# A change to a kernel

A Trainium2 kernel in Tile. Each change is traced through the code before it is run; then its result is given, and at the end why.

## The inputs

From the reference program:

~~~python
D_MODEL = 1024
BATCH = 1
SEQ = 1024
DEPTH = 1
HEAD_DIM = 64
ROPE_THETA = 10000.0
EPS = 1e-6
ATTN_SCALE = HEAD_DIM ** -0.5
Q_BLOCK = 128
DSA_HEADS = 8
DSA_Q_RANK = 256
DSA_KV_RANK = 128
IDX_HEADS = 8
IDX_DIM = 64
IDX_SCALE = IDX_HEADS ** -0.5 * IDX_DIM ** -0.5
DSA_TOPK_MAX = 256
NSA_HEADS = 8
NSA_KV_HEADS = 2
NSA_GROUP = NSA_HEADS // NSA_KV_HEADS
CMP_BLOCK = 32
CMP_STRIDE = 16
SLC_BLOCK = 64
SLC_COUNT = 16
WINDOW = 512
FORCE_BONUS = 1e4
MIX_WIDTH = DSA_HEADS * HEAD_DIM + NSA_HEADS * HEAD_DIM
IN_SIZES = (DSA_Q_RANK, DSA_KV_RANK, IDX_DIM, IDX_HEADS,
            NSA_HEADS * HEAD_DIM, 3 * 2 * NSA_KV_HEADS * HEAD_DIM, NSA_HEADS * 3)
IN_WIDTH = sum(IN_SIZES)
MEM_LEN = 256
XATTN_HEADS = 4
XATTN_HEAD_DIM = 128
D_FF = 4 * D_MODEL
kernel_name = "hybrid_dsa_nsa_memory_block"
~~~

The reference program's inputs, by name, type and shape:

~~~text
x: float32 [1, 1024, 1024]
mem: float32 [1, 256, 1024]
norm1_g: float32 [1, 1024]
w_in: float32 [1, 1024, 1760]
dsa_cq_g: float32 [1, 256]
dsa_ckv_g: float32 [1, 128]
w_dsa_uq: float32 [1, 256, 512]
w_dsa_ukv: float32 [1, 128, 128]
w_idx_q: float32 [1, 256, 512]
idx_k_ln_g: float32 [1, 64]
idx_k_ln_b: float32 [1, 64]
dsa_qn_g: float32 [1, 64]
dsa_kn_g: float32 [1, 64]
nsa_cmp_pe: float32 [1, 2, 32, 64]
w_nsa_cmp: float32 [1, 2, 32, 64, 64]
nsa_qn_g: float32 [1, 64]
nsa_kn_g: float32 [1, 3, 64]
w_out: float32 [1, 1024, 1024]
norm2_g: float32 [1, 1024]
mem_norm_g: float32 [1, 1024]
w_xq: float32 [1, 1024, 512]
w_xk: float32 [1, 1024, 512]
w_xv: float32 [1, 1024, 512]
xq_norm_g: float32 [1, 128]
xk_norm_g: float32 [1, 128]
w_xo: float32 [1, 512, 1024]
norm3_g: float32 [1, 1024]
w_ff_in: float32 [1, 1024, 4096]
w_ff_out: float32 [1, 4096, 1024]
~~~

## The kernel

This version passes the check below. Parts that the changes do not touch are left out, as marked.

~~~python
import math
from contextlib import ExitStack, contextmanager
import numpy as np
import concourse.bass as bass
import concourse.tile as tile
from concourse import mybir
F32 = mybir.dt.float32
F32R = mybir.dt.float32r
BF16 = mybir.dt.bfloat16
U32 = mybir.dt.uint32
I32 = mybir.dt.int32
I16 = mybir.dt.int16
U16 = mybir.dt.uint16
AF = mybir.ActivationFunctionType
ALU = mybir.AluOpType
AX = mybir.AxisListType
BF = mybir.dt.np(BF16)
PSUM = bass.MemoryType.PSUM
DRAM = bass.MemoryType.DRAM
P = 128
L = 1024
DM = 1024
NT = L // P
PARTS = ((0, 4), (4, 4))
EPS = 1e-6
BIG = 1e30
TOPK = 256
IDX_SCALE = 8 ** -0.5 * 64 ** -0.5
XSCALE = 128 ** -0.5
NCMP = 63
KG = 2
NS = 4
G = 3
RINGS = {
    "p1": {"x4": 4, "st": 2, "relu": 4, "wraw": 4, "whi": 6, "wlo": 6, "c8": 4, "c4": 2, "kraw": 5},
    "p2": {"x4": 3, "relu": 3, "wlo": 4, "c8": 3, "c4": 1, "kraw": 4},
    "dn": {"b4": 4, "h": 12, "relu": 4, "wraw": 2, "whi": 4, "wlo": 4},
    "res": {"b4": 4, "g": 2},
    "d2": {"b4": 4, "xo": 2, "h": 8, "relu": 4, "wraw": 6, "whi": 8, "wlo": 8},
    "d4": {"w": 2, "hh": 10, "hl": 10},
    "d3": {"h": 12, "relu": 2, "wraw": 3, "whi": 9, "wlo": 9},
}
PSUMS = {"p1": {"D": 4, "M": 3, "C": 1}, "main": {"S": 2, "PT": 2, "PV": 1, "D": 2, "M": 1}}
TAGS = {"p1": ("D", "M", "C"), "p2": ("D", "M", "D"), "dn": ("D", "M"), "d2": ("S", "PT"), "d3": ("D", "M")}
PLAN_HEAD = ("ag", "av")
PLAN_MAIN = ("ag",)
PLAN_TAIL = ("av",)
SLC, WIN, DSA, IDX = 0, 2, 4, 5
CF = 64
CMP_WITH = (WIN, SLC)
_INS = ["x", "mem", "w_dsa_ukv", "w_ff_out", "norm2_g", "mem_norm_g", "xk_norm_g", "norm3_g"]
def shape_constants():
    half = 32
    inv = (10000.0 ** (-(np.arange(half, dtype=np.float32) / np.float32(half)).astype(np.float64))).astype(np.float32)
    ang = (np.arange(L, dtype=np.float32)[:, None] * inv[None, :]).astype(np.float64)
    cos, sin = np.cos(ang).astype(np.float32), np.sin(ang).astype(np.float32)
    c2 = np.concatenate([cos, cos], 1)
    s2 = np.concatenate([-sin, sin], 1)
    end = np.minimum(np.arange(64) * 16 + 31, L - 1)
    i = np.arange(P)
    masks = np.zeros((P, 640), np.float32)
    masks[:, :128] = np.where(i[None, :] > i[:, None], 0.0, BIG)
    masks[:, 512:] = np.where(i[None, :] <= i[:, None], 0.0, BIG)
    tt = np.arange(L).reshape(NT, P)
    n = np.arange(64)
    cm = np.where((n[None, None, :] * 16 + 31 <= tt[:, :, None]) & (n < NCMP), 0.0, BIG).astype(np.float32)
    return {
        "c_ident": np.eye(P, dtype=np.float32),
        "c_trig": np.ascontiguousarray(np.concatenate([cos, s2], 1).reshape(NT, P, 96).transpose(1, 0, 2)),
        "c_ctab": np.tile(np.stack([c2[end], s2[end]], 1), (2, 1, 1)),
        "c_masks": masks.astype(BF),
        "c_cmask": np.ascontiguousarray(cm.transpose(1, 0, 2)).astype(BF),
    }
W_IN_CHUNKS = {4: [(968, 256)], 0: [(0, 256)], 1: [(256, 200), (1736, 24)], 5: [(1224, 256)], 6: [(1480, 256)],
               2: [(456, 256)], 3: [(712, 256)]}
TILED = ("w_out", "w_xq", "w_xk", "w_xv", "w_xo", "w_dsa_uq", "w_idx_q", "w_ff_in")
ROWS = ("dsa_cq_g", "dsa_ckv_g", "nsa_kn_g1", "nsa_kn_g1", "nsa_kn_g2", "nsa_kn_g2", "dsa_kn_g", "idx_k_ln_g", "idx_k_ln_b",
        "dsa_qn_g", "nsa_qn_g", "nsa_kn_g0", "xq_norm_g")
# ... lines 79 to 94 left out
TC_ARGS = {"schedule_with_timeline_sim": True}
PACES = (1.5, 1.35, 1.35, 1.75, 1.75)
REST = 70.0
def drain(gen):
    for _ in gen:
        pass
# ... lines 101 to 114 left out
def until_first(ga, ta, gb, tb):
    da = db = 0.0
    while True:
        if da * tb <= db * ta:
            w = next(ga, None)
            if w is None:
                return
            da += w
        else:
            db += next(gb, None) or tb
        yield
# ... lines 126 to 130 left out
        held = part > len(projected)
# ... lines 132 to 151 left out
def chain(*gens):
    for x in gens:
        yield from x
def alternate(*streams):
    streams = list(streams)
    i = 0
    while streams:
        i %= len(streams)
        w = next(streams[i], None)
        if w is None:
            streams.pop(i)
        else:
            i += 1
            yield w
def take(gen, amount):
    done = 0.0
    while done < amount:
        w = next(gen, None)
        if w is None:
            return
        done += w
        yield w
def build(nc, tc, I, C, out):
    v, s, g, te = nc.vector, nc.scalar, nc.gpsimd, nc.tensor
    ctx = ExitStack()
    W = {n: I[n][0] for n in I}
    cst = ctx.enter_context(tc.tile_pool(name="cst", bufs=1))
    dr = ctx.enter_context(tc.tile_pool(name="dr", bufs=1, space=DRAM))
    psum = {"pool": None, "n": None}
    at_pool = tc.tile_pool(name="at", bufs=1, side="right", reuse_waits="tile")
    at = at_pool.__enter__()
    sp_pool = tc.tile_pool(name="sp", bufs=1, side="right", reuse_waits="tile")
    srow = sp_pool.__enter__()
    pre_pool = tc.tile_pool(name="pre", bufs=1, reuse_waits="tile")
    pre = pre_pool.__enter__()
    p1_pool, p1_psum = tc.tile_pool(name="p1", bufs=1, reuse_waits="tile"), tc.tile_pool(name="ps1", bufs=1, space=PSUM)
    p1 = p1_pool.__enter__()
    psum.update(pool=p1_psum.__enter__(), n=PSUMS["p1"])
    def pst(tag, shape):
        return psum["pool"].tile(shape, F32, tag=tag, name="ps" + tag, bufs=psum["n"][tag],
                                 padded_shape=[P, 512 // int(np.prod(shape[2:]))] + list(shape[2:]))
    def ring(pool, tag, shape, dt=F32):
        n = RINGS[pool.name if isinstance(pool.name, str) else "dn"][tag]
        return pool.tile(shape, dt, tag=tag, name=tag, bufs=n)
    def row(ap):
        return ap[None, :]
    def const(name, shape, pool=cst):
        t = pool.tile(shape, F32, tag=name, name=name)
        nc.sync.dma_start(t, C[name])
        return t
    def const16(name, shape):
        t = at.tile(shape, BF16, tag=name, name=name)
        nc.sync.dma_start(t, C[name])
        return t
    def rows_of(dst, o):
        nc.sync.dma_start(dst, C["rows"][:, o:o + dst.shape[-1]].to_broadcast(list(dst.shape)))
    def swap(x):
        return halves(x)[..., ::-1, :]
    def halves(x):
        if len(x.shape) == 2:
            return x.rearrange("p (j i) -> p j i", j=2)
        return x.rearrange("p h (j i) -> p h j i", j=2)
    def mm(o, a, b, start, stop):
        te.matmul(o, a, b, start=start, stop=stop)
    def small(pool, tag, w, dt=F32, bufs=2, p=P):
        return pool.tile([p, w], dt, tag=tag, name=tag, bufs=bufs)
    late = {}
    gains = {"norm1_g": at.tile([P, DM // P], F32, tag="g1", name="g1")}
    nc.scalar.dma_start(gains["norm1_g"], C["norm1_gT"])
    ident = cst.tile([P, P], F32, tag="c_ident", name="c_ident")
    r1 = at.tile([P, NT], F32, tag="r1", name="r1")
    consts = cst.tile([P, 2], F32, tag="consts", name="consts")
    mhalf, ones = consts[:, 0:1], consts[:, 1:2]
    v.memset(mhalf, -0.5)
    v.memset(ones, 1.0)
    def rsqrt_of(pool, ss, n, w, tag):
        ms = small(pool, tag + "ms", w)
        v.tensor_scalar(ms, ss, 1.0 / n, EPS, op0=ALU.mult, op1=ALU.add)
        r = small(pool, tag + "r", w)
        g.tensor_tensor(r, ms, mhalf[:, 0:1].to_broadcast([P, w]), op=ALU.pow)
        return r
    def split_ps(src, hi, lo, by=None):
        if by is None:
            late["round"] = s.activation(hi, src, AF.Copy).ins
            late["split"] = v.tensor_tensor(lo, src, hi, op=ALU.subtract).ins
        else:
            s.activation(hi, src, AF.Identity, scale=by)
            v.scalar_tensor_tensor(lo, src, by, hi, op0=ALU.mult, op1=ALU.subtract)
    def factor(pool, x_t, junk, r):
        s.activation(junk, x_t, AF.Square)
        part_ = small(pool, "nrd", P)
        v.tensor_reduce(part_, junk.rearrange("p k c -> p c k"), axis=AX.X, op=ALU.add)
        ss = pst("M", [P, 1])
        mm(ss, part_, ones, True, True)
        ms = small(pool, "nms", 1)
        v.tensor_scalar(ms, ss, 1.0 / DM, EPS, op0=ALU.mult, op1=ALU.add)
        g.tensor_tensor(r, ms, mhalf, op=ALU.pow)
    def split_x(x_t, xs):
        s.activation(xs[0], x_t, AF.Copy)
        v.tensor_tensor(xs[1], x_t, xs[0], op=ALU.subtract)
    plan = {"i": 0, "w": PLAN_MAIN}
    def split_w(raw, hi, lo, by=None, gain=None):
        h, l = by or plan["w"][plan["i"] % len(plan["w"])]
        plan["i"] += 0 if by else 1
        if gain is not None:
            for k in range(raw.shape[1]):
                s.activation(hi[:, k, :], raw[:, k, :], AF.Identity, scale=gain[:, k:k + 1])
            for k in range(raw.shape[1]):
                v.scalar_tensor_tensor(lo[:, k, :], raw[:, k, :], gain[:, k:k + 1], hi[:, k, :],
                                       op0=ALU.mult, op1=ALU.subtract)
            return
        if h == "a":
            s.activation(hi, raw, AF.Copy)
        elif h == "v":
            v.tensor_copy(hi, raw)
        else:
            g.tensor_scalar(hi, raw, 1.0, 1.0, op0=ALU.mult, op1=ALU.mult)
        (v if l == "v" else g).tensor_tensor(lo, raw, hi, op=ALU.subtract)
    def load_w(pool, shape, *srcs, gain=None):
        raw = ring(pool, "wraw", shape)
        for dst, src in srcs:
            nc.sync.dma_start(dst(raw), src)
        hi, lo = ring(pool, "whi", shape, F32R), ring(pool, "wlo", shape, F32R)
        split_w(raw, hi, lo, None, gain)
        return hi, lo
    made, behind = {}, []
    def keep_behind(n):
        while len(behind) > n:
            for dst, src in behind.pop(0):
                nc.sync.dma_start(dst, src.bitcast(F32))
    def keep_split(key, ws):
        kept = [dr.tile(list(w.shape), F32, tag=f"W{a}{key[0]}_{key[1]}", name=f"W{a}{key[0]}_{key[1]}") for a, w in enumerate(ws)]
        made[key] = kept
        behind.append(list(zip(kept, ws)))
        keep_behind(4)
    ORDER = {4: (0, 1), 0: (2, 0), 1: (1, 2), 5: (0, 1), 6: (2, 0), 2: (1, 2), 3: (1, 2)}
    def load_split(pool, chunk, h):
        where = ORDER[chunk][h]
        got = []
        for k in (2 * h, 2 * h + 1):
            srcs = made[chunk, k]
            if where == 0:
                both = pre.tile([P, 2, KG, 256], F32R, tag="w", name="w", bufs=2)
                ws = [both[:, a] for a in range(2)]
            elif where == 1:
                ws = [pre.tile(list(src.shape), F32R, tag="w1", name="w1", bufs=4) for src in srcs]
# ... lines 298 to 304 left out
    def load_whole(pool, shape, *srcs):
        wholes["i"] += 1
        if pool.name == "p2" and wholes["i"] % 2 == 0:
            raw = pre.tile(shape, F32, tag="w1", name="w1", bufs=4)
        else:
            raw = ring(pool, ("whi", "wlo")[wholes["i"] % 2], shape)
        for dst, src in srcs:
            nc.sync.dma_start(dst(raw), src)
        return [raw]
    turns = {"i": 0}
    banks = {}
    def bank(pool, shape):
        turns["i"] += 1
        tags = banks[pool.name]
        return pst(tags[turns["i"] % len(tags)], shape)
    def to_T(pool, x_t, xs, nk, tags=None):
        for c in range(0, nk, 4):
            m = min(4, nk - c)
            turns["i"] += 1
            tag = tags[turns["i"] % len(tags)] if tags else TAGS[pool.name][1]
            pt = pst(tag, [P, m, P])
            for j in range(m):
                te.transpose(pt[:, j, :], x_t[:, (c + j) * P:(c + j + 1) * P], ident)
            if len(xs) == 2:
                split_ps(pt, xs[0][:, c:c + m, :], xs[1][:, c:c + m, :])
            elif c % 8 == 0:
                s.activation(xs[0][:, c:c + m, :], pt, AF.Copy)
            else:
                v.tensor_copy(xs[0][:, c:c + m, :], pt)
    def norm_T2(pool, x_t, gb, xs, tags=None):
        ss = small(pool, "nss", 1)
        s.activation(xs[0], x_t.rearrange("p (k c) -> p k c", c=P), AF.Square, accum_out=ss)
        r = rsqrt_of(pool, ss, DM, 1, "n")
        for c in range(0, DM, 512):
            xn = ring(pool, "relu", [P, 512])
            v.scalar_tensor_tensor(xn, x_t[:, c:c + 512], r[:, 0:1], gb[c // 512], op0=ALU.mult, op1=ALU.mult)
            to_T(pool, xn, [x[:, c // P:c // P + 4] for x in xs], 4, tags)
    def tile_of(wsrc, k0, kn, parts, chunk=None):
        if chunk is not None:
            return C[f"{wsrc}{chunk}"][k0 // KG]
        (c0, n), = parts
        if isinstance(wsrc, str):
            return C[wsrc][c0 // n, k0 // KG]
        return wsrc[k0 * P:(k0 + kn) * P, c0:c0 + n].rearrange("(k p) n -> p k n", p=P)
    LAST_FIRST = (4, 5, 6, 7, 0, 1, 2, 3)
    def weights(pool, xs, nk, wsrc, parts, chunk=None, ks=None, gain=None):
        w = sum(n for _, n in parts)
        if chunk is not None and (chunk, 0) in made:
            for h in range(nk // KG // 2):
                yield from load_split(pool, chunk, h)
            return
        for k0 in (ks or range(nk))[::KG]:
            kn = min(KG, nk - k0)
            srcs = [(lambda r: r, tile_of(wsrc, k0, kn, parts, chunk))]
            by = None if gain is None else gain[:, k0:k0 + kn]
# ... lines 360 to 362 left out
            for k in range(kn):
                yield [x[:, k, :] for x in ws]
    def gemm(pool, xs, nk, nt, wsrc, chunks, consume, begun=None, keep=None, ks=None, gain=None):
        for ci, parts in enumerate(chunks):
            w = sum(n for _, n in parts)
            gr = begun[ci] if begun and ci < len(begun) else list(
                weights(pool, xs, nk, wsrc, parts, None if keep is None else keep + ci, ks, gain))
            for t in range(nt):
                pt = pst(TAGS[pool.name][0], [P, w])
                for i, k in enumerate(ks or range(nk)):
                    if len(xs) == 1:
                        mm(pt, xs[0](t, k), gr[i][0], i == 0, i == nk - 1)
                        continue
                    wh, wl = gr[i]
                    xh, xl = xs[0](t, k), xs[1](t, k)
                    mm(pt, xh, wh, i == 0, False)
                    mm(pt, xh, wl, False, False)
                    mm(pt, xl, wh, False, i == nk - 1)
                consume(ci, t, pt)
                yield nk * (5 - len(xs)) * w / 2400.0
    def row_by_row(pool, xs, nk, nt, wsrc, chunks, consume):
        gs = [list(weights(pool, xs, nk, wsrc, parts)) for parts in chunks]
        for t in range(nt):
            for ci, (parts, gr) in enumerate(zip(chunks, gs)):
                yield from gemm(pool, [lambda _, k, x=x, t=t: x(t, k) for x in xs], nk, 1, wsrc, [parts],
                                lambda c, u, pt, ci=ci, t=t: consume(ci, t, pt), [gr])
    def xT(pool, nt, whole=False):
        parts = [pool.tile([P, DM // P, nt * P], F32 if whole else F32R, tag="x" + n, name="x" + n)
                 for n in ("h" if whole else "hl")]
        return (parts, [lambda t, k, x=x: x[:, k, t * P:(t + 1) * P] for x in parts],
                lambda t: [x[:, :, t * P:(t + 1) * P] for x in parts])
    def gain(pool, src, tag="x4"):
        gb = ring(pool, tag, [P, DM])
        nc.sync.dma_start(gb, row(src).to_broadcast([P, DM]))
        return gb
    def gain2(pool, src):
        gs = [ring(pool, "h", [P, 512]) for _ in range(2)]
        for i, gb in enumerate(gs):
            nc.sync.dma_start(gb, row(src[i * 512:(i + 1) * 512]).to_broadcast([P, 512]))
        return gs
    qraw = [[[dr.tile([P, n, 256], F32, tag=f"q{k}{t}{c}", name=f"q{k}{t}{c}") for c in range(2)] for t, n in PARTS]
            for k in range(3)]
    oT_dr = [[dr.tile([P, 4, P], F32, tag=f"o{t}{c}", name=f"o{t}{c}") for c in range(2)] for t in range(NT)]
    KX = [[dr.tile([P, 2, 256], F32R, tag=f"KX{a}{c}", name=f"KX{a}{c}") for c in range(2)] for a in range(2)]
    VX = [[dr.tile([P, 2, 256], F32R, tag=f"VX{a}{c}", name=f"VX{a}{c}") for c in range(2)] for a in range(2)]
    x2_dr = [dr.tile([P, DM], F32, tag=f"x2{t}", name=f"x2{t}") for t in range(NT)]
    ahead = {}
    def load_x(t):
        ahead[t] = small(srow, "S", L, bufs=NS).rearrange("p (k c) -> p k c", c=P)
        return nc.sync.dma_start(ahead[t], C[f"x_T{t}"])
    def norm_ahead(pool):
# ... lines 414 to 430 left out
    def constants():
        sm = pre.tile([P, 960], F32, tag="sm", name="sm")
        ctab = sm[:, 832:960].rearrange("p (a d) -> p a d", d=64)
        rows_of(sm[:, 0:832], 0)
        nc.sync.dma_start(ctab, C["c_ctab"])
        v.tensor_tensor(ctab[:, 0, :], ctab[:, 0, :], qg[:, 2, :], op=ALU.mult)
        v.tensor_tensor(ctab[:, 1, :], ctab[:, 1, :], qgs[:, 2, :], op=ALU.mult)
        return sm
    def project(pool, part, late, st):
# ... lines 440 to 443 left out
        if not whole:
            def w_in_of(chunk):
                return weights(pool, xf, DM // P, "w_in", W_IN_CHUNKS[chunk], chunk, None, gains["norm1_g"])
# ... lines 447 to 451 left out
            for t in range(1, nt):
                load_x(t)
            nc.sync.dma_start(ident, C["c_ident"])
            late["next"] = list(w_in_of(0))
            yield 1.0
# ... lines 457 to 467 left out
        KT = []
# ... lines 469 to 473 left out
        def stage_q(k, c, t, pt):
            if t == 0:
                qst[:] = [ring(pool, "x4" if whole else "c8" if k == 0 else "st", [P, nt, 256])]
            if k != 1 and t % 2 == part:
                late["evicted"] = v.tensor_copy(qst[0][:, t, :], pt).ins
            elif k == 1:
                s.activation(qst[0][:, t, :], pt, AF.Identity, scale=r1[:, t0 + t:t0 + t + 1])
            else:
                s.activation(qst[0][:, t, :], pt, AF.Copy)
            if t == nt - 1:
                nc.sync.dma_start(qraw[k][part][c], qst[0])
        def consume(ci, t, pt):
            T = t0 + t
# ... lines 487 to 510 left out
            if ci == 4:
# ... lines 512 to 515 left out
                for a in range(4):
                    te.transpose(p2[:, a, :], kd[:, a, :, :].rearrange("p b d -> p (b d)"), ident)
                for kv in range(2):
                    src = p2[:, kv * 2:kv * 2 + 2, :]
                    s.activation(KT[kv][0:64, :, t * P:(t + 1) * P], src[0:64], AF.Copy)
                    v.tensor_copy(KT[kv][64:128, :, t * P:(t + 1) * P - 1], src[64:128, :, 1:])
            if ci in (5, 6):
                b = ci - 5
                V = st["V"][b]
# ... lines 525 to 527 left out
        def w_in(chunks, first, begun=None):
            return gemm(pool, xf, DM // P, nt, "w_in", chunks,
                        lambda ci, t, pt: consume(ci + first, t, pt), begun and [begun], first, None, gains["norm1_g"])
        def consume_kv(ci, t, pt):
            s.activation(kraw[t][:, DSA, :], pt[:, :64], AF.Copy)
            split_ps(pt[:, 64:128], st["Vd"][:, t0 + t, 0, :], st["Vd"][:, t0 + t, 1, :])
        def k_prep():
            for t in range(nt):
                T = t0 + t
# ... lines 537 to 552 left out
                for h0, hn in ((0, 4), (4, 2)):
                    p2 = pst("M", [P, hn, P])
                    for h in range(hn):
                        te.transpose(p2[:, h, :], kd[:, h0 + h, :, :].rearrange("p b d -> p (b d)"), ident)
                    dst = st["K"][:, h0:h0 + hn, CF + T * P:CF + (T + 1) * P]
                    s.activation(dst, p2, AF.Copy)
                    v.tensor_tensor(dst[64:128], p2[64:128], dst[64:128], op=ALU.subtract)
                for u in range(4 if part + t == 0 else 0):
# ... lines 561 to 573 left out
        if whole:
            wkv = [[pool.tile([P, P], F32, tag="wkv", name="wkv")]]
# ... lines 576 to 584 left out
        if not whole:
            late["q"] = pre.tile([P, 4, 64], F32, tag="q", name="q")
            nc.sync.dma_start(late["q"], qraw[1][0][0][:, 0, :].rearrange("p (h d) -> p h d", d=64))
            keep_behind(0)
        def up(k, name):
            xs = [lambda t, k, c=c: c[:, t, k, :] for c in cq]
            chunks = [[(0, 256)], [(256, 256)]]
            begun = [list(weights(pool, xs, 2, name, parts)) for parts in chunks] if whole else None
            return gemm(pool, xs, 2, nt, name, chunks, lambda ci, t, pt: stage_q(k, ci, t, pt), begun)
# ... lines 594 to 598 left out
    def compress(pool, part, KT, pe, st, ctab):
        t0, nt = PARTS[part]
        m0, nm = t0 * 8, nt * 8
        for kv in range(2):
# ... lines 603 to 610 left out
            if part == 0:
                b1 = small(pool, "cb1", 1, p=64)
                s.activation(b1, cp[64:128, 1, nm:n], AF.Copy)
                v.tensor_tensor(cb, cp[0:64, 0, nm:n], b1, op=ALU.add)
            cT = st["cT"][kv]
            s.activation(cT[:, :, m0:m0 + nm], cp[0:64, :, 0:nm], AF.Identity, bias=cb[:, 0:1])
            c1 = ring(pool, "relu", [P, 2, nm])[0:64]
            s.activation(c1, cp[64:128, :, 0:nm], AF.Copy)
            skip = 1 if part == 0 else 0
            dst = cT[:, :, m0 + skip - 1:m0 + nm - 1]
            v.tensor_tensor(dst, dst, c1[:, :, skip:], op=ALU.add)
            p2 = pst("M", [P, P])
            if kv == 0:
                te.transpose(p2[:, 0:64], cT.rearrange("p a n -> p (a n)"), ident[0:64, 0:64])
                ta = ring(pool, "relu", [P, 6, 64])
                ss = small(pool, "kcss", 1)
                s.activation(ta[:, 0, :], p2[:, 0:64], AF.Copy)
                s.activation(ta[:, 1, :], p2[:, 0:64], AF.Square, accum_out=ss)
                r = rsqrt_of(pool, ss, 64, 1, "kc")
# ... lines 630 to 634 left out
                p3 = pst("M", [P, 2, 64])
                te.transpose(p3.rearrange("p a n -> p (a n)"), kcd.rearrange("p a n -> p (a n)"), ident)
                h0 = CMP_WITH[part]
                Kc = st["K"][:, h0:h0 + 2, 0:CF]
                s.activation(Kc, p3, AF.Copy)
                v.tensor_tensor(Kc[64:128], p3[64:128], Kc[64:128], op=ALU.subtract)
            else:
                Vc = st["Vc"][part] = at.tile([P, 2, 2, 64], F32R, tag="Vc", name="Vc", bufs=len(PARTS))
                c2 = ring(pool, "relu", [P, 2, 2, 64])[0:64]
                v.tensor_copy(c2, cT[:, :, None, :].to_broadcast([64, 2, 2, 64]))
                for gg in range(2):
                    te.transpose(p2[:, gg * 64:(gg + 1) * 64], c2[:, gg, :, :].rearrange("p b n -> p (b n)"), ident[0:64, 0:64])
                split_ps(p2.rearrange("p (a d) -> p a d", a=2), Vc[:, :, 0, :], Vc[:, :, 1, :])
            yield 1.0
    def part_of(t):
        return max(i for i, (a, _) in enumerate(PARTS) if a <= t)
    def q_rows(aw, t, kind, hg):
        part = part_of(t)
        if aw is None:
            q = late["q"]
            room = small(srow, "S", L, bufs=NS)
            ta, tb = [room[:, c:c + 256].rearrange("p (h d) -> p h d", d=64) for c in (0, 256)]
            qd = room[:, 512:].rearrange("p (h b d) -> p h b d", h=4, b=2)
            tab = pre.tile([P, 2, 64], F32, tag="qt", name="qt")
# ... lines 659 to 665 left out
        if kind == 2:
            A, B = cos[:, t, None, None, :].to_broadcast([P, 4, 2, 32]), sin[:, t, :]
        else:
            g.tensor_tensor(halves(tab[:, 0, :]), halves(qg[:, kind, :]), cos[:, t, None, :].to_broadcast([P, 2, 32]), op=ALU.mult)
            g.tensor_tensor(tab[:, 1, :], sin[:, t, :], qgs[:, kind, :], op=ALU.mult)
            A, B = halves(tab[:, 0, :])[:, None, :, :].to_broadcast([P, 4, 2, 32]), tab[:, 1, :]
# ... lines 672 to 682 left out
    def q_prep(aw, t, kind, hg):
        qd = late.pop("qd") if "qd" in late else q_rows(aw, t, kind, hg)
        own = ("iqh", "iql", 1) if kind == 2 else ("qh", "ql", 2)
        qh = aw.tile([P, 4, P], F32R, tag=own[0], name=own[0], bufs=own[2])
        ql = aw.tile([P, 4, P], F32R, tag=own[1], name=own[1], bufs=own[2])
        p2 = pst("PT", [P, 4, P])
        for h in range(4):
            te.transpose(p2[:, h, :], qd[:, h, :, :].rearrange("p b d -> p (b d)"), ident)
        split_ps(p2, qh, ql)
        return qh, ql
    def chunks_of(n, ahead=False):
        if n <= (3 if ahead else 4):
            return [(0, n)]
        if ahead and n == 8:
            return [(0, 2), (2, 3), (5, 3)]
        a = n // 2 if ahead else (n + 1) // 2
        return [(0, a), (a, n - a)]
# ... lines 700 to 742 left out
                s.activation(step, over, AF.Sign, bias=nd)
                s.activation(c, step, AF.Identity, scale=-0.5 * (1 << b), bias=c)
                yield 0.1
        last = small(aw, "tkm", 1)
        v.tensor_scalar(last, th[:, 1:2], -1.0, None, op0=ALU.mult)
        v.tensor_scalar(mask, hi, low, None, op0=ALU.is_gt)
        v.scalar_tensor_tensor(mask, lo, last, mask, op0=ALU.is_gt, op1=ALU.add, accum_out=cnt)
        v.tensor_scalar(cnt, cnt, -1.0, float(TOPK), op0=ALU.mult, op1=ALU.add)
        eq = hi.bitcast(BF16)
        v.tensor_scalar(lo, lo, last, None, op0=ALU.is_equal)
        v.scalar_tensor_tensor(eq, hi, low, lo, op0=ALU.is_equal, op1=ALU.mult)
        v.tensor_tensor_scan(lo, eq, eq, 0.0, op0=ALU.add, op1=ALU.bypass)
        v.scalar_tensor_tensor(eq, lo, cnt[:, 0:1], eq, op0=ALU.is_le, op1=ALU.mult)
        v.tensor_tensor(mask, mask, eq, op=ALU.add)
        v.tensor_scalar(mask, mask, 1.0, -BIG, op0=ALU.subtract, op1=ALU.mult)
        st["dm"][t] = mask
        yield 0.1
    def scores(aw, qh, ql, K, kt0, nk, mask, gate, ahead=None):
        sums = small(aw, "sums", 2)
        Ss = []
        for hh in range(2):
            S = small(srow, "S", L, bufs=NS)[:, :nk * P]
            mn = small(aw, "mn", 3, bufs=4)
            for i, (c, n) in enumerate(chunks_of(nk, ahead is not None)):
                f = CF if ahead and i == 0 else 0
                sp = pst("S", [P, f + n * P])
                mv = K(kt0 + c, kt0 + c + n, f)
                mm(sp, qh[hh], mv, True, False)
                mm(sp, ql[hh], mv, False, True)
                if f:
                    ahead(hh, sp[:, 0:f])
                sp = sp[:, f:]
                dst = S[:, c * P:(c + n) * P]
                m = mask(c, n)
                low, so_far = mn[:, i:i + 1], mn[:, i - 1:i] if i else None
                if m is None:
                    v.tensor_scalar(dst, sp, 1.0, so_far, op0=ALU.mult, op1=ALU.min, accum_out=low)
                else:
                    v.tensor_tensor_reduce(out=dst, in0=sp, in1=m, scale=1.0, scalar=so_far if i else 3e38,
                                           op0=ALU.add, op1=ALU.min, accum_out=low)
            s.activation(S, S, AF.Exp, bias=low, scale=-1.0, accum_out=sums[:, hh:hh + 1])
            Ss.append(S)
        v.reciprocal(sums, sums)
        for hh in range(2):
            g.tensor_scalar(Ss[hh], Ss[hh], sums[:, hh:hh + 1], 1.0 if gate is None else gate[:, hh:hh + 1],
                            op0=ALU.mult, op1=ALU.mult)
        return Ss
    def values(aw, pv, Ss, V, kt0, nk, first, last):
        for c in range(0, nk, 2):
            n = min(2, nk - c)
            p2 = pst("PT", [P, n, 2, P])
            for j in range(n):
                for hh, S in enumerate(Ss):
                    te.transpose(p2[:, j, hh, :], S[:, (c + j) * P:(c + j + 1) * P], ident)
            ph = aw.tile([P, 2, 2, P], F32R, tag="ph", name="ph", bufs=2)[:, :n]
            pl = aw.tile([P, 2, 2, P], F32R, tag="pl", name="pl", bufs=2)[:, :n]
            split_ps(p2, ph, pl)
            for j in range(n):
                kt = c + j
                vv = V(kt0 + kt)
                mm(pv, vv, ph[:, j], first and kt == 0, False)
                mm(pv, vv, pl[:, j], False, last and kt == nk - 1)
    def finish(aw, t, c, pv):
        oc = small(aw, "oc", 256)[0:64].rearrange("p (h q) -> p h q", h=2)
        s.activation(oc, pv[64:128], AF.Copy)
        v.tensor_tensor(oc, pv[0:64], oc, op=ALU.add)
        nc.sync.dma_start(oT_dr[t][c // 4][:, c % 4, :].rearrange("(h d) q -> d h q", h=2), oc)
    def pair(qh, ql, p):
        i = 2 * p
        return [qh[:, i + a, :] for a in range(2)], [ql[:, i + a, :] for a in range(2)]
    def causal_mask(t):
        return lambda c, n: causal[:, 512 - n * P:] if c + n == t + 1 else None
    def gate_of(st, t, h0, n, br):
        return st["gi"][:, t, :].rearrange("p (h b) -> p h b", b=3)[:, h0:h0 + n, br]
    def nsa(aw, st, t):
        kt0 = max(0, t - 4)
        def win_mask(c, n):
            if kt0 + c + n == t + 1:
                return causal[:, 512 - n * P:]
            return window[:, :n * P] if c == 0 and t >= 4 else None
        def cmp_probs(hg, p):
            S = small(aw, "cS", P, bufs=1).rearrange("p (h n) -> p h n", h=2)
            S2 = small(aw, "cS2", 2 * P, bufs=1).rearrange("p (h b n) -> p h b n", h=2, b=2)
            mn, sums = small(aw, "cmn", 2), small(aw, "csum", 2)
            gate = gate_of(st, t, hg * 4 + 2 * p, 2, 0)
            def head(h, sp):
                v.tensor_tensor_reduce(out=S[:, h, :], in0=sp, in1=cmask[:, t, :], scale=1.0, scalar=1e29,
                                       op0=ALU.add, op1=ALU.min, accum_out=mn[:, h:h + 1])
                s.activation(S[:, h, :], S[:, h, :], AF.Exp, bias=mn[:, h:h + 1], scale=-1.0,
                             accum_out=sums[:, h:h + 1])
            def gated():
                v.tensor_scalar(sums, sums, 1e-30, None, op0=ALU.max)
                v.reciprocal(sums, sums)
                for h in range(2):
                    g.tensor_scalar(S2[:, h], S[:, h, None, :].to_broadcast([P, 2, 64]), sums[:, h:h + 1],
                                    gate[:, h:h + 1], op0=ALU.mult, op1=ALU.mult)
                return S2
            return head, gated
        def cmp_values(pv, hg, S):
            p2 = pst("PT", [P, 2, P])
            for h in range(2):
                te.transpose(p2[:, h, :], S[:, h].rearrange("p b n -> p (b n)"), ident)
            ph = aw.tile([P, 2, 2, P], F32R, tag="ph", name="cph", bufs=2)[:, 0]
            s.activation(ph, p2, AF.Copy)
            v.tensor_tensor(ph[64:128], p2[64:128], ph[64:128], op=ALU.subtract)
            mm(pv, st["Vc"][part_of(t)][:, hg, :, :].rearrange("p l d -> p (l d)"), ph, True, False)
        branches = {SLC: (0, causal_mask(t)), WIN: (kt0, win_mask)}
        with_cmp = CMP_WITH[part_of(t)]
        for hg in range(2):
            units = []
            for p in range(2):
                acc = []
                for h0 in sorted(branches, key=lambda x: x != with_cmp):
                    b, (kt, mk) = h0 // 2, branches[h0]
                    nk, first = t + 1 - kt, h0 == with_cmp
                    def sc(q, h0=h0, b=b, kt=kt, mk=mk, nk=nk, hg=hg, p=p, first=first):
                        head, gated = cmp_probs(hg, p) if first else (None, None)
                        Ss = scores(aw, *pair(*q, p), lambda c, e, f: st["K"][:, h0 + hg, CF - f + c * P:CF + e * P], kt, nk,
                                    mk, gate_of(st, t, hg * 4 + 2 * p, 2, b + 1), head)
                        return Ss, gated() if first else None
                    def va(Ss, b=b, kt=kt, nk=nk, hg=hg, p=p, acc=acc, first=first):
                        Ss, cS = Ss
                        if first:
                            acc.append(pst("PV", [P, 2, P]))
                            cmp_values(acc[0], hg, cS)
                        values(aw, acc[0], Ss, lambda k: st["V"][b][:, k, hg, :, :].rearrange("p l d -> p (l d)"),
                               kt, nk, False, not first)
                        if not first:
                            finish(aw, t, 4 + hg * 2 + p, acc[0])
                    units.append((0.25 * nk + 0.3 * first, sc, 0.45 * nk + 0.9 * first, va))
            yield (lambda hg=hg: q_prep(aw, t, 1, hg)), units
    def dsa(aw, st, t):
        for hg in range(2):
            units = []
            for p in range(2):
                def sc(q, p=p):
                    mk = causal_mask(t)
                    if t >= 2:
                        mk = lambda c, n: st["dm"][t][:, c * P:(c + n) * P]
                    return scores(aw, *pair(*q, p), lambda c, e, f: st["K"][:, DSA, CF + c * P:CF + e * P], 0, t + 1, mk, None)
                def va(Ss, hg=hg, p=p):
                    pv = pst("PV", [P, 2, P])
                    values(aw, pv, Ss, lambda k: st["Vd"][:, k, :, :].rearrange("p l d -> p (l d)"), 0, t + 1, True, True)
                    finish(aw, t, hg * 2 + p, pv)
                units.append((0.25 * (t + 1), sc, 0.45 * (t + 1), va))
            yield (lambda hg=hg: q_prep(aw, t, 0, hg)), units
    def attention(aw, st):
        groups = [(t, x) for t in range(NT) for x in chain(nsa(aw, st, t), dsa(aw, st, t))]
        q = groups[0][1][0]()
        late = None
        for i, (t, (_, units)) in enumerate(groups):
            nq = None
            for j, (ws, sc, wv, va) in enumerate(units):
                Ss = sc(q)
                done = t if late is None else late[3]
                yield done, ws
                if late is not None:
                    late[1](late[2])
                    yield done, late[0]
                late = (wv, va, Ss, t)
                if j == len(units) // 2 - 1 and i + 1 < len(groups):
                    nq = groups[i + 1][1][0]()
                    yield t, 0.7
            q = nq
        late[1](late[2])
        yield NT, late[0]
    def tile_work(t):
        return 4 * (1.2 + 0.7 * (t + 1) + 0.7 * min(t + 1, 5)) + 4 * 0.7 * (t + 1) + 2.8
    def attend(aw, st):
        main = attention(aw, st)
        held = []
        def of_tile(t):
            while True:
                x = held.pop() if held else next(main, None)
                if x is None:
                    return
                if x[0] > t:
                    held.append(x)
                    return
                yield x[1]
        for t in range(NT):
            if t + 1 in [a for a, _ in PARTS[1:]]:
                yield t, None
            n = {0: 2, 1: 3, 2: NT}.get(t, t + 1)
            side = index_mask(aw, st, n) if n < NT else iter(())
            for w in beside(of_tile(t), tile_work(t), side, 8 * 0.15 * (n + 1) + 3.4):
                yield t, w
        for x in main:
            yield x
    def memory(pool):
        rows = [[ring(pool, "relu", [P, 512]) for c in range(2)] for t in range(2)]
        xkg = ring(pool, "wraw", [P, P])
        mT = [ring(pool, "b4", [P, 4, 2 * P]) for _ in range(2)]
        xf = [lambda t, k: mT[k // 4][:, k % 4, t * P:(t + 1) * P]]
        def norms():
            both = pool.tile([P, 2, DM], F32, tag="xh", name="xh")
# ... lines 939 to 958 left out
        def consume_v(ci, t, pt):
            hl = ring(pool, "relu", [P, 2, 256], F32R)
            split_ps(pt, hl[:, 0, :], hl[:, 1, :])
            for a in range(2):
                g.dma_start(VX[a][ci][:, t, :], hl[:, a, :])
        def consume_k(ci, t, pt):
            raw = ring(pool, "relu", [P, 2, P])
            s.activation(raw, pt.rearrange("p (h d) -> p h d", d=P), AF.Copy)
            sq = ring(pool, "relu", [P, 2, P])
            s.activation(sq, raw, AF.Square)
# ... lines 969 to 979 left out
    def residual_add(x2):
        def add_to(ci, t, pt):
            w = pt.shape[-1]
            dst = x2[t][:, ci * w:(ci + 1) * w]
            v.tensor_tensor(dst, pt, dst, op=ALU.add)
        return add_to
    def norm_of(*a):
        norm_T2(*a)
        yield 1.0
    def heads(pool, nt, xo_of, stepwise=False):
        kx, pts, items, prs = {}, {}, [], {}
        def consume_q(ci, t, pt):
            if t == 0:
                kx["k", ci] = stored(KX, ci)
            items.append(memory_item(ci, t, pt))
            next(items[-1])
            if not stepwise and (ci, t) == (1, nt - 1):
                drain(steps())
# ... lines 998 to 1012 left out
        def stored(src, ci):
            hl = [ring(pool, "h", [P, 2, 256], F32R) for _ in range(2)]
            for a in range(2):
                g.dma_start(hl[a], src[a][ci])
            return hl
# ... lines 1018 to 1050 left out
        def memory_values(ci, us):
# ... lines 1052 to 1054 left out
            for h in range(2):
                p2 = pst(TAGS[pool.name][1], [P, 2, n])
                for k in range(2):
                    for i, t in enumerate(us):
                        te.transpose(p2[:, k, i * P:(i + 1) * P], prs[ci, t][:, h, k * P:(k + 1) * P], ident)
                ph, pl = ring(pool, "h", [P, 2, n], F32R), ring(pool, "h", [P, 2, n], F32R)
                split_ps(p2, ph, pl)
                split.append((ph, pl))
            pv = pst(TAGS[pool.name][0], [P, 2, n])
            for h, (ph, pl) in enumerate(split):
# ... lines 1065 to 1072 left out
            else:
                s.activation(dst[0], pv, AF.Copy)
        return consume_q, steps()
    def between(pool, t0, nt, x2s, keep, res=None, room=None):
# ... lines 1077 to 1118 left out
            def add_to(ci, t, pt):
                cs = slice(ci * 256, (ci + 1) * 256)
                v.tensor_tensor(kept[t][:, cs], pt, x2[t][:, cs], op=ALU.add)
# ... lines 1122 to 1129 left out
    def four_tiles(pool, x2, made):
        four = [[(c * 256, 256)] for c in range(4)]
        room = pool.tile([P, 4, DM], F32, tag="xl", name="xl")
# ... lines 1133 to 1147 left out
        def add(t):
            return lambda ci, _, pt: residual_add(x2)(ci, t, pt)
        def rows_out(t, first=None):
            yield from gemm(pool, begin(t), 8, 1, "w_out", four, add(t), first, None, LAST_FIRST)
        def normed(t):
            return norm_of(pool, x2[t], gb2, xt_of(t))
        def memory_heads(t0):
            if t0 == 0:
                xo = room[:, 2].rearrange("p (k n) -> p k n", k=4)
                xo_of = lambda ci: xo[:, ci * 2:ci * 2 + 2, :]
            else:
                xs = [ring(pool, "h", [P, 2, 2 * P]) for _ in range(2)]
                xo_of = lambda ci: xs[ci]
            consume_q, made["steps", t0] = heads(pool, 2, lambda ci: [xo_of(ci)], True)
            yield from gemm(pool, [lambda t, k: xf[0](t0 + t, k)], 8, 2, "w_xq", [[(0, 256)], [(256, 256)]], consume_q)
            rows = [lambda t, k: xo_of(k // 2)[:, k % 2, t * P:(t + 1) * P]]
            made["xo", t0] = gemm(pool, rows, 4, 2, "w_xo", four, lambda ci, t, pt: residual_add(x2)(ci, t0 + t, pt))
# ... lines 1165 to 1184 left out
    def pre_norms(pool, made, x2s):
        made["x"] = xT(pool, 4)
        made["g"] = gain2(pool, W["norm3_g"])
        for t in range(2):
            yield from norm_of(pool, x2s[t], made["g"], made["x"][2](t))
    def mlp(pool, t0, nt, x2s, made):
# ... lines 1191 to 1193 left out
        def other_norms():
            for t in range(2, nt):
                norm_T2(pool, x2[t], made["g"], xt_of(t))
                yield 1.0
        def feature(pt, gr, f, cols):
            fs = slice(f * P, (f + 1) * P)
            for k in range(8):
                wh, wl = gr[k]
                mm(pt[:, cols], wh[:, fs], xh[:, k, cols], k == 0, False)
                mm(pt[:, cols], wl[:, fs], xh[:, k, cols], False, False)
                mm(pt[:, cols], wh[:, fs], xl[:, k, cols], False, k == 7)
        def first_half(pts, gr):
            for f in range(2):
                feature(pts[f], gr, f, slice(0, 2 * P))
                yield 1.3 * 2
        banks[pool.name] = ("D", "D", "M")
        for f4 in range(8):
            hs = []
            for f2 in range(2):
# ... lines 1213 to 1221 left out
                for f in range(2):
# ... lines 1223 to 1226 left out
                    s.activation(r, r, AF.Square)
                    hh, hl = ring(pool, "h", [P, nt * P], F32R), ring(pool, "h", [P, nt * P], F32R)
                    g.tensor_scalar(hh, r, 1.0, 1.0, op0=ALU.mult, op1=ALU.mult)
                    g.tensor_tensor(hl, r, hh, op=ALU.subtract)
                    hs.append((hh, hl))
                    yield 1.3 * (2 if pts else nt)
            for c in range(2):
                gr = []
                for k in range(4):
                    r0 = (f4 * 4 + k) * P
                    gr.append(load_w(pool, [P, 512], (lambda r: r, W["w_ff_out"][r0:r0 + P, c * 512:(c + 1) * 512])))
                for t in range(nt):
                    pt = bank(pool, [P, 512])
                    ts_ = slice(t * P, (t + 1) * P)
                    for f in range(4):
                        hh, hl = hs[f]
                        wh, wl = gr[f]
                        mm(pt, hh[:, ts_], wh, f == 0, False)
                        mm(pt, hh[:, ts_], wl, False, False)
                        mm(pt, hl[:, ts_], wh, False, f == 3)
                    add_to(c, t, pt)
# ... lines 1248 to 1251 left out
    def mlp_tail(pool, res, x2s, t0, gb3, before_rest, open_wide):
        x2 = {}
        (xh, xl), _, xt_of = xT(pool, 4)
        def start(t):
            if t0 + t in x2s:
                x2[t] = x2s[t0 + t]
            else:
                x2[t] = ring(res, "b4", [P, DM])
                nc.sync.dma_start(x2[t], x2_dr[t0 + t])
            norm_T2(pool, x2[t], gb3, xt_of(t), ("M", "PT") if t > 1 else None)
# ... lines 1262 to 1283 left out
        def down(pt, hs, ws, us):
            for f, ((hh, hl), (wh, wl)) in enumerate(zip(hs, ws)):
                mm(pt, hh[:, us], wh, f == 0, False)
                mm(pt, hh[:, us], wl, False, False)
                mm(pt, hl[:, us], wh, False, f == len(hs) - 1)
        def group(f4, ts, last):
            hs = []
            for pt in features(f4, ts):
# ... lines 1292 to 1294 left out
                s.activation(r, r, AF.Square)
                hh, hl = ring(pool, "h", [P, n], F32R), ring(pool, "h", [P, n], F32R)
                g.tensor_scalar(hh, r, 1.0, 1.0, op0=ALU.mult, op1=ALU.mult)
                g.tensor_tensor(hl, r, hh, op=ALU.subtract)
                hs.append((hh, hl))
                yield 1.3 * len(ts)
            for c in range(2):
                cs = slice(c * 512, (c + 1) * 512)
                ws = []
                for k in range(0, 4, 2):
# ... lines 1305 to 1307 left out
                    for i in range(2):
                        hi, lo = ring(pool, "whi", [P, 512], F32R), ring(pool, "wlo", [P, 512], F32R)
                        split_w(raw[:, i, :], hi, lo)
                        ws.append((hi, lo))
                for t in ts:
                    pt = bank(pool, [P, 512])
# ... lines 1314 to 1318 left out
        def seven(wide, f4, sums, fresh, behind_norms):
            raws = []
            for i in range(2):
                raw = ring(wide, "w", [P, 8, 512])
                for r, at_ in enumerate((slice(0, 8, 7), slice(1, 4, 2))):
                    r0 = (f4 * 4 + 2 * i + r) * P
                    nc.sync.dma_start(raw[:, at_, :], W["w_ff_out"][r0:r0 + P, :].rearrange("p (c n) -> p c n", c=2))
                raws.append(raw)
            T = {"B11": 0, "B21": 1, "T1": 2, "B22": 3, "T2": 4, "T3": 5, "T4": 6, "B12": 7}
            def operand(b):
                ws = []
                for raw in raws:
                    hi, lo = ring(pool, "whi", [P, 512], F32R), ring(pool, "wlo", [P, 512], F32R)
                    with behind_norms(fresh):
                        split_w(raw[:, T[b], :], hi, lo, "av")
                    ws.append((hi, lo))
                return ws
            hs, rs = [], []
            def split_h(x, names):
                n = len(names)
                hh, hl = [ring(wide, "h" + z, [P, 2, 256], F32R) for z in "hl"]
                g.tensor_scalar(hh[:, 0:n, :], x[:, 0:n, :], 1.0, 1.0, op0=ALU.mult, op1=ALU.mult)
                g.tensor_tensor(hl[:, 0:n, :], x[:, 0:n, :], hh[:, 0:n, :], op=ALU.subtract)
                hs[-1].update({nm: (hh[:, u, :], hl[:, u, :]) for u, nm in enumerate(names)})
            for pt in features(f4, (0, 1, 2, 3)):
                r = ring(pool, "relu", [P, 512])
                s.activation(r, pt, AF.Relu)
                a = ring(pool, "h", [P, 2, 256])
                s.activation(a, r.rearrange("p (a n) -> p a n", a=2), AF.Square)
                rs.append(a)
                if len(rs) == 1:
                    hs.append({})
                    split_h(a, ("A11",))
                else:
# ... lines 1353 to 1358 left out
                    v.tensor_tensor(c[:, 1, :], a12, b[:, 1, :], op=ALU.subtract)
                    split_h(b, ("S1", "S2"))
                    split_h(c, ("S3", "S4"))
                    rs = []
# ... lines 1363 to 1367 left out
            for a, b, to in (("A11", "B11", "P1"), ("A12", "B21", (0, 0)), ("S1", "T1", "P5"), ("S4", "B22", (0, 1)),
                             ("S3", "T3", "P7"), ("S2", "T2", "P6"), ("A22", "T4", (2, 0))):
                ws = operand(b)
                for j in range(2):
# ... lines 1372 to 1379 left out
        def combine(sums):
            def add(dst, src):
                v.tensor_tensor(dst, src, dst, op=ALU.add)
            for j in range(2):
                c11, c12, c21, c22 = [x2[t + j][:, c * 512:(c + 1) * 512] for t in (0, 2) for c in range(2)]
                p1_, p5, p6, p7 = [sums[x][j] for x in ("P1", "P5", "P6", "P7")]
                for dst, src in ((c11, p1_), (p6, p1_), (p5, p6), (c12, p5), (c21, p6), (c21, p7), (c22, p5), (c22, p7)):
                    add(dst, src)
                    yield 0.7
# ... lines 1389 to 1400 left out
        def behind_norms(fresh):
            with ExitStack() as both:
                for ins in normed if fresh else ():
                    both.enter_context(tc.issue_after(ins))
                yield
        sums = {x: [wide.tile([P, 512], F32, tag=f"{x}{j}", name=f"{x}{j}") for j in range(2)] for x in ("P1", "P5", "P6", "P7")}
# ... lines 1407 to 1413 left out
    st = {
        "K": at.tile([P, 6, CF + L], F32R, tag="K", name="K"),
        "V": [at.tile([P, NT, 2, 2, 64], F32R, tag=f"V{b}", name=f"V{b}") for b in range(2)],
        "Vd": at.tile([P, NT, 2, 64], F32R, tag="Vd", name="Vd"),
        "Vc": {},
        "cT": [at.tile([64, 2, 64], F32, tag=f"cT{kv}", name=f"cT{kv}") for kv in range(2)],
        "cb": [at.tile([64, 1], F32, tag=f"cb{kv}", name=f"cb{kv}") for kv in range(2)],
        "wi": at.tile([P, NT, 8], F32, tag="wi", name="wi"),
        "gi": at.tile([P, NT, 24], F32, tag="gi", name="gi"),
# ... lines 1423 to 1430 left out
    qg = at.tile([P, 3, 64], F32, tag="qg", name="qg")
    rows_of(qg.rearrange("p a d -> p (a d)"), 832)
    v.tensor_scalar(qg[:, 0:2, :], qg[:, 0:2, :], -1.0, None, op0=ALU.mult)
    qgs = at.tile([P, 3, 64], F32, tag="qgs", name="qgs")
    v.tensor_copy(halves(qgs), swap(qg))
    late["small"] = constants()
    late["pe"] = p1.tile([P, 2, 32], F32, tag="pe", name="pe")
    nc.sync.dma_start(late["pe"], C["pe_T"])
    for _ in range(PARTS[0][1]):
        next(head)
    trig = const("c_trig", [P, NT, 96], at)
    cos, sin = trig[:, :, 0:32], trig[:, :, 32:96]
    masks = const16("c_masks", [P, 640])
    window, causal = masks[:, 0:512], masks[:, 128:640]
    cmask = const16("c_cmask", [P, NT, 64])
    xqg = cst.tile([P, 128], F32, tag="xqg", name="xqg")
# ... lines 1447 to 1451 left out
    psum.update(pool=ctx.enter_context(tc.tile_pool(name="ps", bufs=1, reuse_waits="tile", space=PSUM)), n=PSUMS["main"])
    aw_pool = tc.tile_pool(name="aw", bufs=1, side="right", reuse_waits="tile")
    dn_pool = tc.tile_pool(name="dn", bufs=1, reuse_waits="tile")
    aw = aw_pool.__enter__()
    projected = []
    late["x2s"] = {}
    def fill():
        for part in range(1, len(PARTS)):
            with tc.tile_pool(name="p2", bufs=1, reuse_waits="tile") as p2:
                yield from project(p2, part, late, st)
            projected.append(part)
        pre_pool.__exit__(None, None, None)
        dn = dn_pool.__enter__()
# ... lines 1465 to 1470 left out
        rows = dn.tile([P, 2, 8 * 256], F32, tag="xh", name="xh")
        room = [rows[:, 0, :].rearrange("p (t k n) -> p t k n", t=2, k=8),
                dn.tile([P, 2, 8, 256], F32, tag="xl", name="xl"), rows[:, 1, :].rearrange("p (k n) -> p k n", k=8)]
# ... lines 1474 to 1479 left out
    res_pool = tc.tile_pool(name="res", bufs=1, side="right", reuse_waits="tile")
# ... lines 1481 to 1484 left out
    d2_pool = tc.tile_pool(name="d2", bufs=1, side="right", reuse_waits="tile")
# ... lines 1486 to 1492 left out
    d3_pool = tc.tile_pool(name="d3", bufs=1, reuse_waits="tile")
    d3 = d3_pool.__enter__()
    d4_pool = tc.tile_pool(name="d4", bufs=1, side="right", reuse_waits="tile")
    def open_wide():
        d2_pool.__exit__(None, None, None)
        return d4_pool.__enter__()
# ... lines 1499 to 1503 left out
def kernel(**inputs):
# ... lines 1505 to 1507 left out
    arrays, I, C = {}, {}, {}
    for name in _INS:
        a = np.ascontiguousarray(inputs[name])
        arrays[f"in_{name}_dram"] = a
        I[name] = nc.dram_tensor(f"in_{name}_dram", a.shape, mybir.dt.from_np(a.dtype), kind="ExternalInput").ap()
    for name, a in {**shape_constants(), **laid_out({n: np.asarray(v) for n, v in inputs.items()})}.items():
        a = np.ascontiguousarray(a)
        arrays[f"in_{name}_dram"] = a
        C[name] = nc.dram_tensor(f"in_{name}_dram", a.shape, mybir.dt.from_np(a.dtype), kind="ExternalInput").ap()
    out = nc.dram_tensor("out_0_dram", (1, L, DM), F32, kind="ExternalOutput").ap()
# ... lines 1518 to 1522 left out
~~~

## The check

Each version is built for the chip and then run in the instruction-level simulator with its race detector on. The run must end, and the outputs must be finite and agree with the reference within bounds. A version can fail by a data race, a semaphore race, a deadlock, NaN or inf, wrong values, a read of memory that it has not written, or a refusal by the build. The simulator fills memory that was never written with NaN and refuses most reads of bytes that still belong to an earlier tile. Tile gives a tile its slot at its first write; tiles of one tag take their slots in the order in which the code first writes them, while other ready work may be reordered; a deadlock over slots is found when the kernel is built. The race detector takes semaphore waits and drains, with what follows from them, as order. Queue order serves between TensorE's matmuls and transposes, except in the row-tile case below; on another engine it does not order a compute instruction's write after an earlier compute instruction's read, whatever the distance. It also counts as data races, when nothing orders them, two engines on one PSUM bank and 32-partition quadrant, reads included; two matmuls from different row tiles of one tiling mode into one bank and quadrant; and two Pool instructions in which different Q7 cores both read or both write the same 16 partitions, the cores being counted from each operand's start partition. A wait on an engine's compute instruction covers its earlier compute instructions. Most reads of SBUF or PSUM bytes last written under another tensor's name are refused, padding included.

## Change 1, to the kernel above

~~~diff
--- before.py
+++ after.py
@@ -29,7 +29,7 @@
 XSCALE = 128 ** -0.5
 NCMP = 63
 KG = 2
-NS = 4
+NS = 2
 G = 3
 RINGS = {
     "p1": {"x4": 4, "st": 2, "relu": 4, "wraw": 4, "whi": 6, "wlo": 6, "c8": 4, "c4": 2, "kraw": 5},
@@ -221,6 +221,7 @@
     ident = cst.tile([P, P], F32, tag="c_ident", name="c_ident")
     r1 = at.tile([P, NT], F32, tag="r1", name="r1")
     consts = cst.tile([P, 2], F32, tag="consts", name="consts")
+    identr = at.tile([P, P], F32R, tag="identr", name="identr")
     mhalf, ones = consts[:, 0:1], consts[:, 1:2]
     v.memset(mhalf, -0.5)
     v.memset(ones, 1.0)
@@ -786,14 +787,19 @@
         for hh in range(2):
             g.tensor_scalar(Ss[hh], Ss[hh], sums[:, hh:hh + 1], 1.0 if gate is None else gate[:, hh:hh + 1],
                             op0=ALU.mult, op1=ALU.mult)
-        return Ss
+        out_ = []
+        for S in Ss:
+            S2 = aw.tile([P, L], F32R, tag="S2", name="S2", bufs=2)[:, :nk * P]
+            nc.sync.dma_start(S2.bitcast(F32), S)
+            out_.append(S2)
+        return out_
     def values(aw, pv, Ss, V, kt0, nk, first, last):
         for c in range(0, nk, 2):
             n = min(2, nk - c)
             p2 = pst("PT", [P, n, 2, P])
             for j in range(n):
                 for hh, S in enumerate(Ss):
-                    te.transpose(p2[:, j, hh, :], S[:, (c + j) * P:(c + j + 1) * P], ident)
+                    te.transpose(p2[:, j, hh, :].bitcast(F32R), S[:, (c + j) * P:(c + j + 1) * P], identr)
             ph = aw.tile([P, 2, 2, P], F32R, tag="ph", name="ph", bufs=2)[:, :n]
             pl = aw.tile([P, 2, 2, P], F32R, tag="pl", name="pl", bufs=2)[:, :n]
             split_ps(p2, ph, pl)
@@ -887,6 +893,7 @@
                 units.append((0.25 * (t + 1), sc, 0.45 * (t + 1), va))
             yield (lambda hg=hg: q_prep(aw, t, 0, hg)), units
     def attention(aw, st):
+        s.activation(identr, ident, AF.Copy)
         groups = [(t, x) for t in range(NT) for x in chain(nsa(aw, st, t), dsa(aw, st, t))]
         q = groups[0][1][0]()
         late = None
~~~

### Trace

1. The hunks in the diff's order.
   - `NS = 4` becomes 2. This is the `bufs` of tag "S" in pool `sp` (`srow`), used by `load_x`, by `q_rows` when `aw is None`, and by `scores`. Each slot is 1024 x 4 = 4096 bytes per partition.
   - `identr`, [128,128] F32R in pool `at`, 512 bytes per partition.
   - `scores`: two tiles `S2` [128,1024] F32R, tag "S2", bufs 2, in `aw`. Each is filled by a sync DMA from `S`. The list returned now holds `S2`.
   - `values`: the transpose has F32R input, F32R identity and an F32R view of PSUM tile "PT".
   - `attention`: `s.activation(identr, ident, AF.Copy)` at the start of the generator.

2. Bytes, identrity first written. `ident` is filled by `nc.sync.dma_start(ident, C["c_ident"])` in `project`, which runs under `next(head)` before `aw` opens. `attention` is a generator, so its Copy is traced at its first `next`, before any `sc` or `va`. `identr` is read only in `values`. All 128 x 128 elements are written, under its own name. Values 0 and 1 are exact in any float format. This closes.

3. S2 extent. For t = 0, nk = 1: `[:, :128]` is written, and `values` reads `S[:, 0:128]`. For t = 4 in the window branch, kt0 = 0 and nk = 5, so 640 columns are written and c = 0, 2, 4 reads columns up to 640, with n = 1 at c = 4. For t = 7 in the selected branch nk = 8 and 1024 columns are written and read. No read passes the written part. The source `S` has the same slice `[:, :nk * P]`, and both DMA sides view F32, so no cast is asked of the sync queue; the Trainium skill's page on DMA ties casts to the GpSimd queue and counts a float32r destination as a cast. The bitcast avoids exactly that.

4. Order around the DMA. Pool writes `Ss[hh]` in place, then sync reads it, then TensorE reads `S2`. These are different engines on tracked tiles, so waits are generated from the accesses. The next writer of an "S" slot is VectorE (`tensor_scalar` or `tensor_tensor_reduce`), and it must wait for the release of the old tile, whose last reader is this DMA. The next writer of an "S2" slot is a DMA that waits for the transposes. No bytes are shared without such a release.

5. Does S2 with two slots lock up? `attention` calls `Ss = sc(q)` for unit j before `late[1](late[2])`, the values of unit j-1.
   Unit 0: S2 tiles a0, a1 take both slots. Unit 1: scores fill S, and the DMA into b0 needs a0's slot. The readers of a0 are the transposes of `va` for unit 0, traced after that DMA.
   Does any of those transposes need b0? They need a "PT" bank, `identr` and a0. "PT" tiles in code order are q_prep's, then `cmp_values` and `values` of unit 0; the "PT" tiles of unit 1 come later. The "PV" tile of unit 0 is first in its ring, and the `ph`/`pl` tiles come in the same order. None waits on b0.
   The transposes are ready while the DMA is not, and ready work may be placed ahead of it. The order of first writes inside tag "S2" stays a0, a1, b0, b1. No cycle.

6. The same for tag "S" with two slots. Unit 1's S tiles need unit 0's released. Their last reader is the DMA into a0 and a1, which needs nothing of unit 1. Unit 2's S tiles wait for the DMAs into b0 and b1, hence for the values of unit 0, then for nothing of unit 2.
   Inside one unit both S tiles are live together, since `v.reciprocal(sums, sums)` covers both heads: exactly two slots are needed and two exist.
   A middle trip: unit 9's `sp` banks (tag "S", 2 in PSUM) are released by VectorE ops that write S of unit 9. Those wait for DMA 8, which waits for values 7. Values use PT and PV, not the PSUM tag "S". The chain runs backwards only.
   Last trip: after the loop `late[1](late[2])` reads the last pair, and nothing is allocated behind it.

7. PV across units. In `nsa`, `acc[0]` lives from the first branch's `va` to the second's. The PV ring has one bank. The second branch's S2 waits for the first branch's transposes only, and not for the end of `acc[0]`. So the held bank does not enter the loop. It closes on `finish`, which depends on values of the two branches only.

8. The other users of "S". `load_x` for t = 1..3 writes S slots in order; tile t = 2 waits for the readers of an earlier tile. The consumption (`norm_ahead`, parts of `project`) is left out. The printed helpers `factor` and `split_x` take one tile each, which needs no later tile. `q_rows(None, ...)` holds one slot through `qd` until the first `q_prep`, which precedes the first `sc`; then it frees. Whether `index_mask` takes an "S" slot is not printed.

9. Is the F32R transpose legal? Input, identity and output are all F32R, 4 bytes wide. The Trainium skill's PSUM page has transposes write the input dtype uncast, and its pairing rule concerns only 1- and 2-byte elements. So each element lands at its own address. `p2` is then read by `split_ps` as F32, under the same tile. Output slices `p2[:, j, hh, :]` are 128 contiguous words. For n = 2 the tile is 2 x 2 x 128 x 4 = 2048 bytes, one bank. The F32R operand is filled by DMA rather than by an engine that rounds; a builder rule about that is not printed. `keep_split` moves F32R data through F32 DRAM tiles, but the load back is in `load_split`, partly unseen.

10. Values. S2 holds full fp32 bits. If a transpose moves them uncast, `split_ps` gets the same numbers as before. If the engine rounded F32R on input, `pl` would be near zero and the probabilities would keep only the high part. That would be a small relative error, and it comes after the index selection, so no top-k choice moves. The uncast statement supports exactness, without naming float32r.

11. PSUM sharing. The bank's writers are TensorE full-array transposes as before. Readers are ScalarE (`hi`) then VectorE (`lo`), the latter depending on `hi`. The `cmp_values` transpose still uses `ident` with F32. Nothing new meets in a bank.

12. Space. `sp` shrinks by 2 x 4096 = 8192 bytes, `aw` grows by 2 x 4096 = 8192, `at` by 512. The net is +512 bytes while `aw` is open, and -7680 during the first phase. The total cannot be formed from the printed lines, and the growth is small.

13. Weighing. No certain fault was found. The riskiest new access is the DMA into the two-slot "S2" ring, issued before the previous unit's reads in code order. It closes on `te.transpose(p2[:, j, hh, :].bitcast(F32R), ...)` of the previous unit, needing nothing from the new one. Remaining risks are a builder refusal of an F32R operand filled by an F32 DMA, the 512 bytes, and rounding in the transpose. The forecast is a pass.

Verdict before the run: it passes the check (chance of passing: 60 in 100).

### Result

The version passed the check.

## Why change 1 passed

A near version deadlocked:

~~~text
DeadlockException: Deadlock detected!
Tile S2_3367 (needed by I-3368, InstDMACopy from kernel.py::793) is waiting for a slot of tag 'S2' (without tag= or offset=, a tile's tag is its name) of pool 'aw' (bufs=1); all of that tag's slots are held by S2_3365.
Tile S_3423 (needed by I-3428, InstCustomDveAnt from kernel.py::782) is waiting for a slot of tag 'S' (without tag= or offset=, a tile's tag is its name) of pool 'sp' (bufs=2); all of that tag's slots are held by S_3353, S_3416.
[cut]
~~~

From that version to this one:

~~~diff
--- before.py
+++ after.py
@@ -790,5 +790,5 @@
         out_ = []
         for S in Ss:
-            S2 = aw.tile([P, L], F32R, tag="S2", name="S2", bufs=1)[:, :nk * P]
+            S2 = aw.tile([P, L], F32R, tag="S2", name="S2", bufs=2)[:, :nk * P]
             nc.sync.dma_start(S2.bitcast(F32), S)
             out_.append(S2)
~~~

The easiest place to break is the pair of heads in one unit. `scores` fills one `S2` per head, and `values` consumes them interleaved: for each `j`, `for hh, S in enumerate(Ss)` transposes both heads into one `p2`, and `split_ps(p2, ph, pl)` needs both. So once `nk` is above 1, both `S2` tiles must be live together, as counted below. `tag="S2", name="S2", bufs=2` gives exactly that.

With `bufs=1`, the message shows S2_3367, needed by the DMA I-3368, waiting for the slot held by S2_3365. Likely these are the second and first head of one unit. From the code, at `nk` above 1 the transposes of the two heads alternate block by block into one `p2`, in queue order, so the first head's second block comes behind the second head's first. That needs the second head, while the first head still has blocks to read. Which reader of S2_3365 was stuck is cut off. The blocked DMA also keeps its source: S_3353 and S_3416 hold both "S" slots and S_3423 waits, likely the old second head and the next unit's first.

With two slots, the next unit's DMAs wait only for the previous unit's transposes, which need nothing newer. `scores` itself needs two `S` tiles at once, and `NS = 2` then suffices for it, because each is freed once it is normalised and copied, which needs no newer tile. The deciding rule, that a tile waits for a free slot of its tag, comes from the message.

The trace in hindsight. Step 5 decided it, with step 6: with a0 and a1 in the two slots, the older unit's transposes need no newer tile, and two `S` slots cover one unit. Step 13 puts the risk between units; the near version shows the tighter need, likely the two heads of one unit, which step 5 covers only by saying that they "take both slots". The pass settles, for the build and simulator, the F32R operand filled through an F32 DMA view (step 9), the values (step 10) and the 512 added bytes (step 12). Step 8 rested on left-out lines in `norm_ahead`, `project` and `index_mask`, and step 2 on the unprinted definition of `head`. Rounding of F32R transposes on the chip: not run.

To carry over. When a change adds a staging tile inside a per-head loop, count how many of them the consumer interleaves before it can release one, then check that the tag's `bufs` covers that and that the source ring frees without any newer tile.
